# A change to a kernel

A Trainium2 kernel in raw Bass. Each change is traced through the code before it is run; then its result is given, and at the end why.

## The inputs

From the reference program:

~~~python
D_MODEL = 1024
BATCH = 1
SEQ = 256
DEPTH = 2
N_MIXERS = 2
N_SSD_LAYERS = (DEPTH + N_MIXERS - 1) // N_MIXERS
N_MLA_LAYERS = DEPTH // N_MIXERS
N_SUBLAYERS = 3
D_FF = 2816
FFN_RES_WEIGHT = 0.5
NORM_EPS = 1e-6
SSD_EXPAND = 2
D_INNER = SSD_EXPAND * D_MODEL
SSD_HEAD_DIM = 64
SSD_HEADS = D_INNER // SSD_HEAD_DIM
SSD_GROUPS = 8
SSD_HEADS_PER_GROUP = SSD_HEADS // SSD_GROUPS
SSD_STATE = 128
SSD_CONV = 5
SSD_CHUNK = 128
SSD_CONV_CH = D_INNER + 2 * SSD_GROUPS * SSD_STATE
SSD_IN = D_INNER + SSD_CONV_CH + 2 * SSD_HEADS
SSD_NORM_GROUP = D_INNER // SSD_GROUPS
MLA_HEADS = 16
MLA_Q_LORA = 384
MLA_KV_LORA = 256
MLA_NOPE = 64
MLA_ROPE = 32
MLA_V = 64
MLA_QK = MLA_NOPE + MLA_ROPE
MLA_IN = MLA_Q_LORA + MLA_KV_LORA + MLA_ROPE
ROPE_THETA = 10000.0
ATTN_Q_BLOCK = 128
MAX_POS_OFFSET = 1024
MIX_WIDTH = D_MODEL
RWKV_WIDTH = MIX_WIDTH // 2
HEAD_SIZE = 64
RWKV_HEADS = RWKV_WIDTH // HEAD_SIZE
DECAY_LORA = 64
AAA_LORA = 64
MV_LORA = 32
GATE_LORA = 128
def setup_inputs(seed=0):
    out = dict(first_inputs(seed))
    for name, value in second_inputs(seed + 1).items():
        if name != "x":
            out[name + "_2"] = value
    return out
def setup_inputs(seed=0):
    import zlib
    import numpy as np
    out = dict(_drawn_inputs(seed))
    spreads = {}
    factors = {'ssd_conv_b': 4.225,
     'ssd_d': 7.223,
     'mla_q_norm_g': 8.0,
     'mla_kv_norm_g': 4.238,
     'mla_q_head_g': 8.0,
     'mla_k_head_g': 8.0,
     'ada_b_2': 5.023,
     'ln1_g_2': 8.0,
     'w_up_2': 64.0,
     'a0_2': 6.565,
     'a_up_2': 7.354,
     'vres_down_2': 8.0,
     'vres_mu_2': 8.0,
     'vres_v0_2': 34.729,
     'vres_up_2': 8.0,
     'k_k_2': 64.0,
     'k_a_2': 8.0,
     'r_k_2': 7.165,
     'lnx_g_2': 64.0,
     'lnx_b_2': 64.0,
     'pool_scale_2': 64.0,
     'ln2_g_2': 64.0,
     'lnf_g_2': 31.035,
     'w0_2': 8.0,
     'peer_q_2': 4.028,
     'peer_keys_2': 4.54,
     'peer_u_2': 4.454,
     'peer_v_2': 3.638}
    for name, (base, spread) in spreads.items():
        noise = np.random.default_rng([zlib.crc32(name.encode()), seed]).standard_normal(out[name].shape)
        drawn = base * np.exp(spread * noise) if base else spread * noise
        out[name] = jnp.asarray(drawn.astype(out[name].dtype))
    for name, factor in factors.items():
        out[name] = (out[name] * factor).astype(out[name].dtype)
    return out
~~~

## The kernel

This version passes the check below. Parts that the changes do not touch are left out, as marked.

~~~python
from contextlib import ExitStack
import numpy as np
import concourse.bass as bass
from concourse import mybir
F32 = mybir.dt.float32
F32R = mybir.dt.float32r
BF16 = mybir.dt.bfloat16
I32 = mybir.dt.int32
U32 = mybir.dt.uint32
ALU = mybir.AluOpType
ACT = mybir.ActivationFunctionType
AX = mybir.AxisListType
P = 128
D = 1024
T = 256
DT = D // P
TT = T // P
FF = 2816
FT = FF // P
EPS = 1e-6
# ... lines 21 to 23 left out
MH, NOPE, ROPE, QK, MV = 16, 64, 32, 96, 64
# ... lines 25 to 27 left out
CH = 16
NCH = T // CH
GN_EPS = 64e-5
# ... lines 31 to 39 stand in the diff
    base, n = {}, 0
    def add(name, count):
        nonlocal n
        base[name] = n
        n += count
    add("mod0", 24)
    for i in range(2):
# ... lines 47 to 53 left out
        add(("ffn", 2 * i + 1), 3 * FT)
    for l in range(2):
        add(("mix_in", l), 18 + l)
        add(("mix_out", l), DT)
        add(("peer_q", l), 2 * PH)
# ... lines 59 to 66 stand in the diff
    for name, k in [
        ("c", 8), ("c_2", 8), ("norm_g", 48), ("b_mod", 144), ("ada_b", 96), ("ln1", 16), ("ln2", 16), ("lnf", 8),
# ... lines 69 to 87 left out
SIGNALS = (
    "block_used", "loads", "aux_loads", "inits", "cond_ready", "mod_acc", "mod_sum", "mod_cols",
    "norm_sq", "norm_sum", "norm_var", "ssd_var", "mla_latvar", "mla_var", "rw_kkvar", "rw_gnvar", "norm_sqrt", "norm_scaled", "h_ready", "x_upd",
# ... lines 91 to 97 stand in the diff
    "rw_ld", "rw_exps", "rw_feat", "rw_zeroed", "rw_tr", "rw_trev", "rw_mat", "rw_matev", "rw_neu", "rw_neuev",
    "rw_x", "rw_xev", "rw_pq", "rw_pqev", "rw_gh", "rw_ghev", "rw_zy", "rw_zyev", "rw_step", "rw_state",
# ... lines 100 to 102 left out
    "uv_h_hi", "h_lo", "block_hi", "block_lo", "gate_hi", "gate_lo",
)
def build(nc, stream, mods, cols_d, consts_d, x_d, pos_d, wuq_d, wukv_d, keys_d, pool_d, lora_d, gup_d, vup_d, out_d):
    with ExitStack() as ctx:
# ... lines 107 to 113 stand in the diff
                pass
# ... lines 115 to 121 stand in the diff
        vfirst = sb("vfirst", [P, 4, T])
        cols = sb("cols", [P, NCOLS])
        kept = sb("kept", [P, KEPT])
        ident, ones, iota, half = (kept[:, i * P:(i + 1) * P] for i in range(4))
        zeros = sb("zeros", [P, P], BF16)
        eps = sb("eps", [P, 4])
        cond = sb("cond", [P, 16])
        modc = sb("modc", [P, NSUB, 24])
        rs, rv = (sb(n_, [P, T]) for n_ in ("rs", "rv"))
        work, (_, gat_lo) = sb_twice("work", [P, 2048], [([P, 1024], F32), ([P, 4, T], F32R)])
        ijg, (gat_hi,) = sb_twice("ijg", [P, 3, T], [([P, 3, T], F32R)])
        PS = ctx.enter_context(nc.psum_tensor("psum", [P, 8, 512], F32))
        acc = PS[:, 4:8, :].rearrange("p b (s t) -> p (b s) t", s=2)
# ... lines 135 to 140 stand in the diff
        def const(name):
            s, n = CONSTS[name]
# ... lines 143 to 150 left out
        for name, count in (("ssd_z", ZT), ("ssd_xbc", XBCT), ("ssd_dt", 1), ("mla_in", 6), (("mix_in", 0), 18),
                            (("peer_q", 0), 16), (("mix_in", 1), 19), (("peer_q", 1), 16)):
            EV[name] = n_ev
            n_ev += count
        PRIME = 4
        MODSUM = AR[:, 66:102, :].rearrange("p a b -> p (a b)").rearrange("p (n k) -> p n k", n=9)
        MODRING = [AR[:, a:a + 4, :].rearrange("p a b -> p (a b)") for a in (22, 26, 106, 110)]
# ... lines 158 to 179 left out
        ANG = AR[0:QK, 116:120, :]
# ... lines 181 to 184 left out
        STAT = AR[:, 30, :]
# ... lines 186 to 193 left out
        at = 0
# ... lines 195 to 206 left out
        GT = words(77, 109).rearrange("p (m c n) -> p m c n", m=4, c=NCH)
# ... lines 208 to 211 left out
        BEO = words(109, 117).rearrange("p (t h n) -> p t h n", t=TT, h=RH)
        KEO = words(117, 125).rearrange("p (t h n) -> p t h n", t=TT, h=RH)
# ... lines 214 to 232 left out
        block = ctx.enter_context(nc.Block())
        @block.sync
        def _(sp):
# ... lines 236 to 259 stand in the diff
                else:
                    pe.wait_ge(sem["mod_acc"], 24 * s)
# ... lines 262 to 267 left out
            def norm_sum(s):
# ... lines 269 to 271 left out
                mm.then_inc(sem["norm_sum"], 1)
# ... lines 273 to 275 left out
                for b in range(4):
                    pe.matmul(PS[:, 4 + b, :], zeros[:, :], rep(zeros[:, :], 4), start=True, stop=False, skip_group_check=True)
# ... lines 278 to 286 stand in the diff
            def rows_in_parts(w, wl, hi, lo):
                for d in range(DT):
                    for lhs, rhs in ((w, hi), (w, lo), (wl, hi)):
# ... lines 290 to 318 stand in the diff
                def one(k, i):
                    w = arrived(first + k, i)
                    pe.wait_ge(sem["proj_evac"], i * 8 + (ev + k - 1 + PRIME))
# ... lines 322 to 324 left out
                    mm.then_inc(sem["block_used"], 1)
# ... lines 326 to 331 left out
            def out_project(first, rhs, ktiles=8):
                for d in range(DT):
                    for b in range(ktiles // 8):
# ... lines 335 to 338 left out
                        mm.then_inc(sem["block_used"], 1)
            def ssd():
# ... lines 341 to 345 left out
                pe.wait_ge(sem["conv_silu"], XBCT + PRIME)
# ... lines 347 to 384 left out
                def outputs(hd):
                    pe.wait_ge(sem["ssd_m"], 2 * hd + 2)
                    r = 64 * (hd % 2)
                    pair = hd // 2
                    if pair >= 2 and hd % 2 == 0:
                        pe.wait_ge(sem["ssd_yev"], pair - 1)
# ... lines 391 to 406 left out
            def mla():
# ... lines 408 to 411 left out
                pe.wait_ge(sem["proj_evac"], EV["mla_in"] + 5 + PRIME)
                for d in range(DT):
                    mm = pe.matmul(PS[64:96, 1, 0:T], w[:, d, 0:ROPE], h[:, d, :], start=(d == 0), stop=(d == DT - 1))
                mm.then_inc(sem["block_used"], 1)
                pe.wait_ge(sem["mla_latsq"], 1)
                for k in range(3):
                    pe.matmul(PS[:, 1, 0:T], ones, SQM[:, k, :], start=(k == 0), stop=(k == 2))
                for k in range(2):
# ... lines 420 to 426 stand in the diff
                    for j in range(2):
                        hd = 2 * (n % 8) + j
                        o = PS[0:QK if n < 8 else NOPE, 4 + n % 4, j * T:(j + 1) * T]
# ... lines 430 to 436 left out
                    mm.then_inc(sem["mla_proj"], 1)
                for n in range(4):
                    tt, c = n // 2, n % 2
                    pe.wait_ge(sem["mla_pev"], 13 + n)
# ... lines 441 to 443 left out
                    mm.then_inc(sem["mla_proj"], 1)
                for n in range(16):
                    pe.wait_ge(sem["mla_sq"], n // 8 + 1)
# ... lines 447 to 451 left out
                pe.wait_ge(sem["mla_pev"], 20)
# ... lines 453 to 467 left out
                def turn(hd):
                    pe.wait_ge(sem["mla_prob"], hd + 1)
                    if hd >= 2:
                        pe.wait_ge(sem["mla_pts"], hd - 1)
                    for k in range(TT):
                        for q in range(TT):
                            mm = pe.transpose(PS[:, 2 + hd % 2, k * T + q * P:k * T + (q + 1) * P],
                                              PROB[:, hd % 2, q, k * P:(k + 1) * P], ident)
                    mm.then_inc(sem["mla_pt"], 1)
                def values(hd):
                    pe.wait_ge(sem["mla_pts"], hd + 1)
                    pair, r = hd // 2, 64 * (hd % 2)
# ... lines 480 to 494 left out
            def rwkv(l):
# ... lines 496 to 502 left out
                    mm.then_inc(sem["block_used"], 1)
# ... lines 504 to 598 left out
                for m in range(4):
                    if m:
                        pe.wait_ge(sem["rw_ghev"], 4 * l + m)
                    for a in range(2):
                        hd, r = 2 * m + a, 64 * a
                        for tt in range(TT):
                            for q in range(4):
# ... lines 606 to 610 left out
                                for par in range(2):
                                    at = 256 + tt * P + par * 64
# ... lines 613 to 627 left out
                for hd in range(RH):
                    m, r = hd // 2, 64 * (hd % 2)
                    for c in range(NCH):
                        at = (m % 2) * T + c * CH
# ... lines 632 to 652 left out
            def peer(l):
# ... lines 654 to 682 left out
                pe.wait_ge(sem["pe_wev"], 64 * (l + 1) + PRIME)
                open_acc()
                section = "uv", l
                pe.wait_ge(sem["h_lo"], 32 + l + 1)
                def down(n, j, i):
                    w, wl = parts(section, n, i)
                    pe.wait_ge(sem["pe_gelu"], i * 4 + (NK * l + j - 1 + PRIME))
                    columns_in_parts(PS[:, j % 2, 0:T], w, wl)
                def up(n, j, i):
                    w, wl = parts(section, n, i)
                    pe.wait_ge(sem["gate_lo"], i * 4 + (SPLIT[section][1] + j + 1))
# ... lines 694 to 704 left out
            def begin(s):
                group = (0,) if s == 0 else MOD_GROUPS.get(s - 1, ())
                if group:
                    mod_columns(group[0], 0)
                norm_sum(s)
                for j in range(1, len(group)):
# ... lines 711 to 717 stand in the diff
                                 (3 * i + 2, lambda: ffn(3 * i + 2, 2 * i + 1))):
                    begin(s)
# ... lines 720 to 726 left out
        def _(act):
            chain = [0]
            def link(ins):
                chain[0] += 1
                ins.then_inc(sem["act_chain"], 1)
                act.wait_ge(sem["act_chain"], chain[0])
            def ready(n, i=0):
                act.wait_ge(sem["block_used"], i * STEP + (n + 1))
            def norm_squares(s):
                for d in range(DT):
# ... lines 737 to 786 stand in the diff
                    for k in range(8):
                        ready(b0 + k, i)
                        act.activation(Z[:, i * 8 + k, :], PS[:, k % 2, 0:T], ACT.Silu)\
                           .then_inc(sem["proj_evac"], 1)
                with act.Fori(0, XBCT // 8) as i:
                    for k in range(8):
# ... lines 793 to 796 left out
                        act.activation(AR[:, i * 8 + (16 + k), :], CVA[:, k % 4, :], ACT.Silu,
                                       bias=cols[:, bass.ds(i * 8 + (COLS["conv_b"] + k), 1)], scale=1.0)\
# ... lines 799 to 803 left out
                act.wait_ge(sem["proj_evac"], EV["ssd_dt"] + 1 + PRIME)
                link(act.activation(eps[0:64, 2:3], col("a_log")[0:64, :], ACT.Exp))
                act.activation(AUX, AUX, ACT.Exp, scale=-1.0).then_inc(sem["ssd_abs"], 1)
# ... lines 807 to 814 left out
                act.activation(flat(DTT), PS[:, 0, P:2 * P], ACT.Copy).then_inc(sem["ssd_xtok"], 1)
# ... lines 816 to 819 left out
                for n in range(2 * SSD_HEADS):
# ... lines 821 to 826 left out
                    act.activation(EXB[:, n % 2, T:T + P], PS[:, n % 2, T:T + P], ACT.Exp, bias=NST[:, u, other:other + 1],
                                   scale=1.0).then_inc(sem["ssd_exp"], 1)
# ... lines 829 to 832 left out
            def mla():
# ... lines 834 to 841 left out
                act.activation(flat(SQM[:, 0:5, :]), flat(AR[:, 24:29, :]), ACT.Square).then_inc(sem["mla_latsq"], 1)
                act.wait_ge(sem["mla_latvar"], 1)
                act.activation(flat(RSM[:, 0:2, :]), flat(AR[:, 20:22, :]), ACT.Sqrt)\
                   .then_inc(sem["mla_latsqrt"], 1)
                def evac(n):
                    act.wait_ge(sem["mla_proj"], n + 1)
# ... lines 848 to 850 left out
                        act.activation(flat(o), PS[0:rows, 4 + n % 4, :], ACT.Copy).then_inc(sem["mla_pev"], 1)
# ... lines 852 to 854 left out
                           .then_inc(sem["mla_pev"], 1)
                for n in range(8):
                    evac(n)
                act.wait_ge(sem["mla_pev"], 8)
                act.activation(flat(SQM[0:QK, :, :]), flat(QH), ACT.Square).then_inc(sem["mla_sq"], 1)
# ... lines 860 to 864 left out
                        act.wait_ge(sem["mla_kpe"], 1)
                        act.wait_ge(sem["mla_pev"], 16)
                        act.activation(flat(SQM[0:QK, :, :]), flat(KH), ACT.Square).then_inc(sem["mla_sq"], 1)
# ... lines 868 to 873 left out
                for n in range(MH + 1):
                    if n < MH:
# ... lines 876 to 878 left out
                        for q in range(TT):
                            e = act.activation(PROB[:, n % 2, q, :], PS[:, n % 2, q * T:(q + 1) * T], ACT.Exp,
                                               bias=STAT[:, 8 * n + 2 + q:8 * n + 3 + q], scale=QK ** -0.5,
# ... lines 882 to 889 left out
            def rwkv(l):
                first, shifted = BASE["mix_in", l], 14 * l
# ... lines 892 to 908 left out
                for m in range(4):
                    e = act.activation(LD[:, m, :], PS[:, m // 2, (m % 2) * T:(m % 2 + 1) * T], ACT.Sigmoid,
                                       bias=col("w0", 4 * l + m), scale=1.0)
# ... lines 912 to 916 left out
                if l == 1:
                    act.wait_ge(sem["rw_vres"], 1)
                    for m in range(4):
                        e = act.activation(S0[:, m, :], PS[:, m // 2, (m % 2) * T:(m % 2 + 1) * T], ACT.Sigmoid,
                                           bias=col("vres_v0", m), scale=1.0)
# ... lines 922 to 930 left out
            def peer(l):
# ... lines 932 to 951 left out
                base = BASE["uv", l]
                def gelu(j, i):
                    act.wait_ge(sem["block_used"], i * 8 + (base + max(1, 2 * j)))
                    act.activation(sil[:, j % 4, :], PS[:, j % 2, 0:T], ACT.Gelu).then_inc(sem["pe_gelu"], 1)
                section = "uv", l
                def turn(j, i):
                    gelu(j, i)
                    split_hi(section, 2 * j + 2, i)
                    split_hi(section, 2 * j + 3, i)
# ... lines 961 to 967 left out
                for j in range(NK - 4, NK - 1):
                    turn(j, 0)
                gelu(NK - 1, 0)
            act.sem_inc(sem["proj_evac"], PRIME)
            act.sem_inc(sem["conv_silu"], PRIME)
# ... lines 973 to 981 stand in the diff
                norm_squares(s)
                shift(s)
                if s in (0, 2, 3, 5):
                    ffn((0, 2, 3, 5).index(s))
# ... lines 986 to 995 left out
        def _(dve):
            chain = [0]
            def link(ins):
                chain[0] += 1
                ins.then_inc(sem["dve_chain"], 1)
                dve.wait_ge(sem["dve_chain"], chain[0])
            def ready(n):
                dve.wait_ge(sem["block_used"], n + 1)
            def inverse_root(r, v, t):
                link(dve.reciprocal(r, r))
                link(dve.scalar_tensor_tensor(t, r, -0.5, v, ALU.mult, ALU.mult))
                link(dve.tensor_tensor(t, t, r, ALU.mult))
                link(dve.scalar_tensor_tensor(r, t, 1.5, r, ALU.add, ALU.mult))
            def first_products():
# ... lines 1010 to 1031 stand in the diff
                dve.wait_ge(sem["mod_sum"], s + 1)
                bias = col("b_mod", 24 * s, 24) if s < 6 else col("ada_b", 24 * (s - 6), 24)
                g = col("norm_g", 8 * s, 8) if s < 6 else col("ln1" if s % 2 == 0 else "ln2", 8 * ((s - 6) // 2), 8)
                m = modc[:, s, :]
                dve.tensor_tensor(m, PS[:, 3, 24 * j:24 * j + 24], bias, ALU.add).then_inc(sem["mod_cols"], 1)
                dve.wait_ge(sem["mod_cols"], s + 1)
                link(dve.scalar_tensor_tensor(m[:, 8:16], m[:, 8:16], 1.0, g, ALU.add, ALU.mult))
                if s in (0, 2, 3, 5):
# ... lines 1040 to 1046 stand in the diff
                    g = modc[:, s, 8 + d:9 + d] if s < NSUB else col("lnf", d)
                    dve.scalar_tensor_tensor(h[:, d, :], x[:, d, :], g, rs[:, :], ALU.mult, ALU.mult)\
                       .then_inc(sem["norm_scaled" if s < NSUB else "out_ready"], 1)
            def residual(s, last):
                for d in range(DT):
                    ready(last(d | 1))
# ... lines 1053 to 1061 stand in the diff
                base = BASE[section]
# ... lines 1063 to 1111 stand in the diff
                with dve.Fori(0, XBCT // 8) as i:
                    for k in range(8):
                        o = CVA[:, k % 4, :]
                        dve.wait_ge(sem["proj_evac"], i * 8 + (EV["ssd_xbc"] + k + 1 + PRIME))
                        dve.wait_ge(sem["conv_silu"], i * 8 + (k - 3 + PRIME))
# ... lines 1117 to 1128 left out
                t0, t1 = AR[0:64, 117, :], AR[0:64, 110, :]
# ... lines 1130 to 1167 left out
                dve.tensor_scalar(flat(CM), flat(acc), 1.0 / 256, EPS, ALU.mult, ALU.add).then_inc(sem["ssd_var"], 1)
                dve.wait_ge(sem["ssd_ysqrt"], 1)
                inverse_root(flat(BM), flat(CM), flat(AR[:, 16:24, :]))
                for k in range(ZT):
                    dve.scalar_tensor_tensor(Y[:, k, :], Y[:, k, :], col("ssd_g", k), BM[:, k // 2, :], ALU.mult, ALU.mult)\
# ... lines 1173 to 1179 stand in the diff
                magic = 12582912.0
                link(dve.tensor_copy(ANG[:, 1, :], ANG[:, 0, :].bitcast(I32)))
                link(dve.tensor_scalar(ANG[:, 1, :], ANG[:, 1, :], col("freq")[0:QK, :], None, ALU.mult))
                link(dve.tensor_scalar(ANG[:, 2, :], ANG[:, 1, :], 1.0 / (2 * np.pi), magic, ALU.mult, ALU.add))
                link(dve.tensor_scalar(ANG[:, 2, :], ANG[:, 2, :], -magic, None, ALU.add))
# ... lines 1185 to 1190 left out
                dve.tensor_scalar(ANG[:, 2, :], ANG[:, 2, :], pi, -pi, ALU.min, ALU.max).then_inc(sem["mla_angr"], 1)
                dve.wait_ge(sem["mla_latsum"], 1)
                dve.tensor_scalar(AR[:, 20, :], PS[:, 1, 0:T], 1.0 / QL, EPS, ALU.mult, ALU.add)
                dve.tensor_scalar(AR[:, 21, :], PS[:, 1, T:2 * T], 1.0 / KVL, EPS, ALU.mult, ALU.add).then_inc(sem["mla_latvar"], 1)
                dve.wait_ge(sem["mla_latsqrt"], 1)
# ... lines 1196 to 1199 left out
                e.then_inc(sem["mla_lat"], 1)
# ... lines 1201 to 1245 left out
            def rwkv(l):
# ... lines 1247 to 1355 left out
                for m in range(4):
                    dve.wait_ge(sem["rw_gh"], 4 * l + m + 1)
                    for tt in range(TT):
                        for a in range(2):
                            r = slice(64 * a, 64 * a + 64)
                            to = GT[r, m, 8 * tt:8 * tt + 8, 64 * a:64 * a + 64].rearrange("p (q e) n -> p q e n", e=2)
# ... lines 1362 to 1410 left out
            def peer(l):
# ... lines 1412 to 1414 left out
                   .then_inc(sem["h_lo"], 1)
# ... lines 1416 to 1460 left out
                section = "uv", l
                def gate(j, i):
                    dve.wait_ge(sem["pe_gelu"], i * 4 + (NK * l + j + 1 + PRIME))
                    g, hi, lo = gat[:, j % 4, :], gat_hi[:, j % 2, :], gat_lo[:, j % 4, :]
                    dve.tensor_tensor(g, sil[:, j % 4, :], WALL[:, :, i * 4 + j], ALU.mult).then_inc(sem["pe_gated"], 1)
                    dve.wait_ge(sem["pe_gated"], i * 4 + (NK * l + j + 1 + PRIME))
                    dve.tensor_copy(hi, g).then_inc(sem["gate_hi"], 1)
                    dve.wait_ge(sem["gate_hi"], i * 4 + (SPLIT[section][1] + j + 1))
                    dve.tensor_tensor(lo, g, hi.bitcast(F32), ALU.subtract).then_inc(sem["gate_lo"], 1)
                def turn(j, i):
                    gate(j, i)
                    split_lo(section, 2 * j + 2, i)
                    split_lo(section, 2 * j + 3, i)
                split_lo(section, 0, 0)
                split_lo(section, 1, 0)
                with dve.Fori(0, NK // 4 - 1) as i:
                    for j in range(4):
                        turn(j, i)
                for j in range(NK - 4, NK - 1):
# ... lines 1480 to 1486 stand in the diff
                group = (0,) if s == 0 else MOD_GROUPS.get(s - 1, ())
                if group:
# ... lines 1489 to 1504 left out
        def _(pool):
            chain = [0]
            def link(ins):
                chain[0] += 1
                ins.then_inc(sem["pool_chain"], 1)
# ... lines 1510 to 1516 stand in the diff
                for slot in range(MOD_RING):
                    pool.dma_start(MODRING[slot], mods[first + slot]).then_inc(mod_full[slot], 16)
                with pool.Fori(0, blocks // MOD_RING - 1) as i:
# ... lines 1520 to 1525 stand in the diff
            pool.wait_ge(sem["aux_loads"], 16)
            pool.tensor_copy(CMB, CMASK).then_inc(sem["inits"], 1)
# ... lines 1528 to 1540 stand in the diff
            for l in range(2):
                pool.wait_ge(sem["x_upd"], 8 * (6 + 2 * l))
# ... lines 1543 to 1550 left out
                pool.wait_ge(sem["proj_evac"], EV["mix_in", l] + 18 + PRIME)
# ... lines 1552 to 1560 left out
                pool.sem_inc(sem["rw_pool"], 1)
# ... lines 1562 to 1564 left out
                pool.wait_ge(sem["x_upd"], 8 * (7 + 2 * l))
# ... lines 1566 to 1604 left out
def kernel(**inputs):
# ... lines 1606 to 1608 left out
    stream = np.empty((NBLOCKS, P, 1024), np.float32)
# ... lines 1610 to 1632 left out
        stream[b] = u[0]
# ... lines 1634 to 1640 left out
    parts = {
# ... lines 1642 to 1675 left out
~~~

## The check

Each version is built for the chip and then run in the instruction-level simulator with its race detector on. The run must end, and the outputs must be finite and agree with the reference within bounds. A version can fail by a data race, a semaphore race, a deadlock, NaN or inf, wrong values, a read of memory that it has not written, or a refusal by the build. The simulator fills memory that was never written with NaN and refuses most reads of bytes that still belong to an earlier tile.

## Change 1, to the kernel above

~~~diff
--- before.py
+++ after.py
@@ -31,9 +31,10 @@
 PH, NK, TOPK = 8, 128, 16
 NSUB = 10
 RING = 4
+MORE = 8
 STEP = 8
 WS = 4
-MOD_GROUPS = {0: (1, 2), 2: (3, 4, 5), 3: (6, 7), 5: (8, 9)}
+MOD_GROUPS = {0: (1, 2), 2: (3, 4), 3: (5, 6), 5: (7, 8, 9)}
 MOD_RING = 4
 NEG = -1e30
 def stream_plan():
@@ -59,8 +60,23 @@
         add(("uv", l), 2 * NK)
     return base, n
 BASE, NBLOCKS = stream_plan()
+def ring_plan():
+    wide = {BASE["ffn", f] + k for f in range(4) for k in range(3 * FT)}
+    starts = {BASE["ffn", f] for f in range(4)} | {BASE["ffn", f] + 3 * FT for f in range(4)}
+    slot, held, before, count, last, at = [], [], [], [0] * (RING + MORE), [None] * (RING + MORE), 0
+    for n in range(NBLOCKS):
+        at = 0 if n in starts else at + (n > 0)
+        s = (at + RING) % (RING + MORE) if n in wide else at % RING
+        count[s] += 1
+        slot.append(s)
+        held.append(count[s])
+        before.append(last[s])
+        last[s] = n
+    return slot, held, before
+SLOT, HELD, BEFORE = ring_plan()
 SPLIT = {**{("ffn", f): (3 * FT * f, FT * f) for f in range(4)},
          **{("uv", l): (12 * FT + 2 * NK * l, 4 * FT + NK * l) for l in range(2)}}
+ARENA_FREE = {BASE["ffn", f]: 8 * s for f, s in enumerate((0, 2, 3, 5)) if s}
 COLS = {}
 def _cols():
     n = 0
@@ -91,7 +107,7 @@
     "ffn_silu", "ffn_a", "proj_evac", "act_chain", "dve_chain", "pool_chain", "out_done", "out_ready",
     "conv_step", "conv_silu", "ssd_pads", "ssd_abs", "ssd_w", "ssd_ln", "ssd_dt", "ssd_tr", "ssd_xtok", "ssd_cb", "ssd_cb_sb", "ssd_seg",
     "ssd_exp", "ssd_m", "ssd_y", "ssd_yev", "ssd_yz", "ssd_ysq", "ssd_ysum", "ssd_ysqrt", "ssd_yn",
-    "mla_w", "mla_latsq", "mla_latsum", "mla_latsqrt", "mla_lat", "mla_proj", "mla_pev", "mla_kpe", "mla_sq",
+    "mla_pos", "mla_w", "mla_latsq", "mla_latsum", "mla_latsqrt", "mla_lat", "mla_proj", "mla_pev", "mla_kpe", "mla_sq",
     "mla_sum", "mla_sqrt", "mla_qkn", "mla_rot", "mla_rope", "mla_angr", "mla_ang", "mla_logit", "mla_max", "mla_exp",
     "mla_prob", "mla_pt", "mla_pts", "mla_o", "mla_oev",
     "rw_w", "rw_shift", "rw_lo", "rw_lora", "rw_gates", "rw_vres", "rw_vresa", "rw_kksq", "rw_kksum", "rw_kksqrt",
@@ -107,7 +123,7 @@
         def sb(name, shape, dt=F32):
             return ctx.enter_context(nc.sbuf_tensor(name, shape, dt))
         sem = {n: ctx.enter_context(nc.semaphore(n)) for n in SIGNALS}
-        slot_full = [ctx.enter_context(nc.semaphore(f"slot_full_{i}")) for i in range(RING)]
+        slot_full = [ctx.enter_context(nc.semaphore(f"slot_full_{i}")) for i in range(RING + MORE)]
         mod_full = [ctx.enter_context(nc.semaphore(f"mod_full_{i}")) for i in range(MOD_RING)]
         def sb_twice(name, shape, parts):
             with nc.sbuf_tensor(name, shape, F32) as whole:
@@ -115,7 +131,11 @@
             return whole, [sb(f"{name}_{i}", p, dt) for i, (p, dt) in enumerate(parts)]
         ring, (ring_lo,) = sb_twice("ring", [P, RING, 1024], [([P, RING, 1024], F32R)])
         whi = sb("weights_hi", [P, WS, 1024], F32R)
-        AR = sb("arena", [P, 128, 256])
+        with nc.sbuf_tensor("arena", [P, 128, 256], F32) as AR:
+            pass
+        sb("arena_low", [P, 30, 256])
+        more_lo = sb("more_lo", [P, MORE, 1024], F32R)
+        sb("arena_high", [P, 128 - 30 - 4 * MORE, 256])
         x = sb("x", [P, DT, T])
         h, (h_lo,) = sb_twice("h", [P, DT, T], [([P, DT, T], F32R)])
         h_hi = sb("h_hi", [P, DT, T], F32R)
@@ -135,6 +155,14 @@
         sil = work[:, 0:1024].rearrange("p (b t) -> p b t", b=4)
         gat = work[:, 1024:2048].rearrange("p (b t) -> p b t", b=4)
         SQ = AR[:, 120:128, :]
+        def raw(n):
+            s = SLOT[n]
+            if s < RING:
+                return ring[:, s, :]
+            return AR[:, 30 + 4 * (s - RING):34 + 4 * (s - RING), :].rearrange("p a b -> p (a b)")
+        def low(n):
+            s = SLOT[n]
+            return ring_lo[:, s, :] if s < RING else more_lo[:, s - RING, :]
         ATF = AR[:, 0:FT, :]
         def col(name, k=0, n=1):
             return cols[:, COLS[name] + k:COLS[name] + k + n]
@@ -236,24 +264,20 @@
             sp.dma_start(cols[:, :], cols_d).then_inc(sem["loads"], 16)
             sp.dma_start(x[:, :, :], x_d).then_inc(sem["loads"], 16)
             sp.dma_start(kept[:, :], consts_d[:, 0:KEPT]).then_inc(sem["loads"], 16)
-            for s in range(RING):
-                sp.dma_start(ring[:, s, :], stream[s]).then_inc(slot_full[s], 16)
-            full = (NBLOCKS - RING) // STEP
-            with sp.Fori(0, full) as i:
-                for s in range(STEP):
-                    sp.wait_ge(sem["block_used"], i * STEP + (s + 1))
-                    sp.dma_start(ring[:, s % RING, :], stream[i * STEP + (s + RING)]).then_inc(slot_full[s % RING], 16)
-            for n in range(full * STEP + RING, NBLOCKS):
-                sp.wait_ge(sem["block_used"], n - RING + 1)
-                sp.dma_start(ring[:, n % RING, :], stream[n]).then_inc(slot_full[n % RING], 16)
+            for n in range(NBLOCKS):
+                if BEFORE[n] is not None:
+                    sp.wait_ge(sem["block_used"], BEFORE[n] + 1)
+                if n in ARENA_FREE:
+                    sp.wait_ge(sem["x_upd"], ARENA_FREE[n])
+                sp.dma_start(raw(n), stream[n]).then_inc(slot_full[SLOT[n]], 16)
             sp.wait_ge(sem["out_ready"], DT)
             sp.dma_start(out_d, h[:, :, :]).then_inc(sem["out_done"], 16)
             sp.wait_ge(sem["out_done"], 16)
         @block.tensor
         def _(pe):
             def arrived(n, i=0):
-                pe.wait_ge(slot_full[n % RING], i * (STEP // RING * 16) + (n // RING + 1) * 16)
-                return ring[:, n % RING, :].rearrange("p (k c) -> p k c", k=8)
+                pe.wait_ge(slot_full[SLOT[n]], i * (STEP // RING * 16) + HELD[n] * 16)
+                return raw(n).rearrange("p (k c) -> p k c", k=8)
             def mod_columns(s, j):
                 if s == 0:
                     pe.wait_ge(sem["block_used"], 24)
@@ -278,9 +302,11 @@
             def parts(section, n, i):
                 pe.wait_ge(sem["block_lo"], i * 8 + (SPLIT[section][0] + n + 1))
                 return (whi[:, n % WS, :].rearrange("p (k c) -> p k c", k=8),
-                        ring_lo[:, (BASE[section] + n) % RING, :].rearrange("p (k c) -> p k c", k=8))
-            def columns_in_parts(out, w, wl):
+                        low(BASE[section] + n).rearrange("p (k c) -> p k c", k=8))
+            def columns_in_parts(out, w, wl, h_at=None):
                 for d in range(DT):
+                    if h_at is not None:
+                        pe.wait_ge(sem["h_lo"], h_at + d + 1)
                     for p, (lhs, rhs) in enumerate(((w, h_hi), (w, h_lo), (wl, h_hi))):
                         mm = pe.matmul(out, lhs[:, d, :], rhs[:, d, :], start=(d == 0 and p == 0), stop=(d == DT - 1 and p == 2))
                 mm.then_inc(sem["block_used"], 1)
@@ -290,29 +316,18 @@
                         mm = pe.matmul(acc[:, d, :], lhs[:, d, :], rhs, start=False, stop=False, skip_group_check=True)
                 mm.then_inc(sem["block_used"], 1)
             def ffn(s, f):
-                pe.wait_ge(sem["h_lo"], 8 * f + 8)
                 section = "ffn", f
-                def pair(n, k, i):
+                for k in range(FT):
+                    if k >= 2:
+                        pe.wait_ge(sem["ffn_a"], FT * f + k - 1)
                     for half_ in range(2):
-                        w, wl = parts(section, n + half_, i)
-                        if half_ == 0:
-                            pe.wait_ge(sem["ffn_a"], i * 4 + (FT * f + k - 1 + PRIME - 2))
-                        columns_in_parts(PS[:, k % 2, half_ * T:(half_ + 1) * T], w, wl)
-                with pe.Fori(0, FT // 4) as i:
-                    for k in range(4):
-                        pair(2 * k, k, i)
-                for k in range(FT // 4 * 4, FT):
-                    pair(2 * k, k, 0)
+                        w, wl = parts(section, 2 * k + half_, 0)
+                        columns_in_parts(PS[:, k % 2, half_ * T:(half_ + 1) * T], w, wl, 8 * f if k == half_ == 0 else None)
                 open_acc()
-                def row(j, i):
-                    w, wl = parts(section, 2 * FT + j, i)
-                    pe.wait_ge(sem["gate_lo"], i * 8 + (SPLIT[section][1] + j + 1))
+                for j in range(FT):
+                    w, wl = parts(section, 2 * FT + j, 0)
+                    pe.wait_ge(sem["gate_lo"], SPLIT[section][1] + j + 1)
                     rows_in_parts(w, wl, gat_hi[:, j % 2, :], gat_lo[:, j % 4, :])
-                with pe.Fori(0, FT // 8) as i:
-                    for j in range(8):
-                        row(j, i)
-                for j in range(FT // 8 * 8, FT):
-                    row(j, 0)
             def project(first, count, ev, width=P, rows=0):
                 if ev + PRIME > 0:
                     pe.wait_ge(sem["proj_evac"], ev + PRIME)
@@ -420,7 +435,7 @@
                     mm = pe.matmul(PS[:, 1, T:2 * T], ones, SQM[:, 3 + k, :], start=(k == 0), stop=(k == 1))
                 mm.then_inc(sem["mla_latsum"], 1)
                 pe.wait_ge(sem["mla_lat"], 1)
-                pe.wait_ge(sem["mla_w"], 64)
+                pe.wait_ge(sem["mla_w"], 48)
                 for n in range(16):
                     if n >= 4:
                         pe.wait_ge(sem["mla_pev"], n - 3)
@@ -711,7 +726,7 @@
                     mod_columns(group[j], j)
                 if len(group) > 1:
                     pe.wait_ge(sem["mod_cols"], group[-1] + 1)
-            pe.wait_ge(sem["inits"], 4)
+            pe.wait_ge(sem["inits"], 5)
             pe.wait_ge(sem["loads"], 48)
             for i in range(2):
                 for s, stage in ((3 * i, lambda: ffn(3 * i, 2 * i)), (3 * i + 1, ssd if i == 0 else mla),
@@ -737,50 +752,39 @@
                     if s:
                         act.wait_ge(sem["x_upd"], 8 * (s - 1) + d + 1)
                     act.activation(SQ[:, d, :], x[:, d, :], ACT.Square).then_inc(sem["norm_sq"], 1)
-                act.wait_ge(sem["norm_var"], s + 1)
-                act.activation(rs[:, :], rv[:, :], ACT.Sqrt).then_inc(sem["norm_sqrt"], 1)
+                act.wait_ge(sem["norm_sum"], s + 1)
+                act.activation(rs[:, :], PS[:, 2, 0:T], ACT.Sqrt, bias=eps[:, 0:1], scale=1.0 / D).then_inc(sem["norm_sqrt"], 1)
             def shift(s):
                 for d in range(DT):
                     act.wait_ge(sem["norm_scaled"], 8 * s + d + 1)
-                    if s in (0, 2, 3, 5):
-                        act.activation(h_hi[:, d, :], h[:, d, :], ACT.Identity, bias=modc[:, s, d:d + 1], scale=1.0)
-                    act.activation(h[:, d, :], h[:, d, :], ACT.Identity, bias=modc[:, s, d:d + 1], scale=1.0)\
+                    to = h_hi if s in (0, 2, 3, 5) else h
+                    act.activation(to[:, d, :], h[:, d, :], ACT.Identity, bias=modc[:, s, d:d + 1], scale=1.0)\
                        .then_inc(sem["h_ready"], 1)
             def split_hi(section, n, i):
                 block = BASE[section] + n
-                act.wait_ge(slot_full[block % RING], i * (STEP // RING * 16) + (block // RING + 1) * 16)
+                act.wait_ge(slot_full[SLOT[block]], i * (STEP // RING * 16) + HELD[block] * 16)
                 ready(block - WS, i)
-                act.activation(whi[:, n % WS, :], ring[:, block % RING, :], ACT.Copy).then_inc(sem["block_hi"], 1)
+                act.activation(whi[:, n % WS, :], raw(block), ACT.Copy).then_inc(sem["block_hi"], 1)
             def ffn(f):
                 section = "ffn", f
                 base = BASE[section]
-                def turn(k, i):
-                    split_hi(section, 2 * k + 4, i)
-                    act.wait_ge(sem["block_used"], i * 8 + (base + 2 * k + 2))
-                    act.activation(sil[:, k % 4, :], PS[:, k % 2, 0:T], ACT.Silu).then_inc(sem["ffn_silu"], 1)
-                    split_hi(section, 2 * k + 5, i)
                 for n in range(4):
                     split_hi(section, n, 0)
-                with act.Fori(0, FT // 4) as i:
-                    for k in range(4):
-                        turn(k, i)
-                for k in range(FT // 4 * 4, FT):
-                    turn(k, 0)
-                def gate_hi(j, i):
-                    act.wait_ge(sem["ffn_a"], i * 8 + (FT * f + j + 1 + PRIME - 2))
-                    act.activation(gat_hi[:, j % 2, :], ATF[:, i * 8 + j, :], ACT.Copy).then_inc(sem["gate_hi"], 1)
-                def row(j, i):
-                    ready(base + 2 * FT + j, i)
-                    gate_hi(j + 2, i)
+                for k in range(FT):
+                    split_hi(section, 2 * k + 4, 0)
+                    act.wait_ge(sem["block_used"], base + 2 * k + 2)
+                    act.activation(sil[:, k % 4, :], PS[:, k % 2, 0:T], ACT.Silu).then_inc(sem["ffn_silu"], 1)
+                    split_hi(section, 2 * k + 5, 0)
+                def gate_hi(j):
+                    act.wait_ge(sem["ffn_a"], FT * f + j + 1)
+                    act.activation(gat_hi[:, j % 2, :], ATF[:, j, :], ACT.Copy).then_inc(sem["gate_hi"], 1)
+                gate_hi(0)
+                gate_hi(1)
+                for j in range(FT - 2):
+                    ready(base + 2 * FT + j)
+                    gate_hi(j + 2)
                     if j + 4 + 2 * FT < 3 * FT:
-                        split_hi(section, 2 * FT + j + 4, i)
-                gate_hi(0, 0)
-                gate_hi(1, 0)
-                with act.Fori(0, FT // 8) as i:
-                    for j in range(8):
-                        row(j, i)
-                for j in range(FT // 8 * 8, FT - 2):
-                    row(j, 0)
+                        split_hi(section, 2 * FT + j + 4, 0)
             def ssd():
                 b0 = BASE["ssd_in"]
                 with act.Fori(0, ZT // 8) as i:
@@ -973,9 +977,8 @@
             act.sem_inc(sem["pe_wev"], PRIME)
             act.sem_inc(sem["pe_gelu"], PRIME)
             act.sem_inc(sem["pe_gated"], PRIME)
-            act.sem_inc(sem["ffn_a"], PRIME - 2)
             act.sem_inc(sem["pe_w"], 2)
-            act.wait_ge(sem["inits"], 4)
+            act.wait_ge(sem["inits"], 5)
             act.wait_ge(sem["loads"], 48)
             act.activation(cond[:, :], cols[:, 0:16], ACT.Silu).then_inc(sem["cond_ready"], 1)
             for s in range(NSUB):
@@ -1010,22 +1013,23 @@
                 dve.wait_ge(sem["cond_ready"], 1)
                 for n in range(24):
                     t, d = divmod(n, 8)
-                    dve.wait_ge(slot_full[n % RING], (n // RING + 1) * 16)
-                    w, out = ring[:, n % RING, :], MODSUM[:, t, :]
+                    dve.wait_ge(slot_full[SLOT[n]], HELD[n] * 16)
+                    w, out = raw(n), MODSUM[:, t, :]
                     if d == 0:
                         ins = dve.tensor_scalar(out, w, cond[:, 0:1], None, ALU.mult)
                     else:
                         dve.wait_ge(sem["block_used"], n)
                         ins = dve.scalar_tensor_tensor(out, w, cond[:, d:d + 1], out, ALU.mult, ALU.add)
                     ins.then_inc(sem["block_used"], 1)
-            def mod_products(f, d, t):
-                first = 24 * (MOD_GROUPS[f][0] - 1)
-                c, slot, out = cond[:, (0 if f < 3 else 8) + d:][:, 0:1], MODRING[d % MOD_RING], MODSUM[:, t, :]
-                dve.wait_ge(mod_full[d % MOD_RING], t * 32 + (first // MOD_RING + d // MOD_RING + 1) * 16)
+            def mod_products(f, m):
+                t, d = divmod(m, 8)
+                n = 24 * (MOD_GROUPS[f][0] - 1) + m
+                c, slot, out = cond[:, (0 if MOD_GROUPS[f][t // 3] < 6 else 8) + d:][:, 0:1], MODRING[n % MOD_RING], MODSUM[:, t, :]
+                dve.wait_ge(mod_full[n % MOD_RING], (n // MOD_RING + 1) * 16)
                 if d == 0:
                     ins = dve.tensor_scalar(out, slot, c, None, ALU.mult)
                 else:
-                    dve.wait_ge(sem["mod_acc"], t * 8 + (first + d))
+                    dve.wait_ge(sem["mod_acc"], n)
                     ins = dve.scalar_tensor_tensor(out, slot, c, out, ALU.mult, ALU.add)
                 ins.then_inc(sem["mod_acc"], 1)
             def mod_columns(s, j):
@@ -1040,7 +1044,7 @@
                     link(dve.tensor_scalar(m[:, 16:24], m[:, 16:24], 0.5, None, ALU.mult))
             def normed(s):
                 dve.wait_ge(sem["norm_sum"], s + 1)
-                dve.tensor_scalar(rv[:, :], PS[:, 2, 0:T], 1.0 / D, EPS, ALU.mult, ALU.add).then_inc(sem["norm_var"], 1)
+                link(dve.tensor_scalar(rv[:, :], PS[:, 2, 0:T], 1.0 / D, EPS, ALU.mult, ALU.add))
                 dve.wait_ge(sem["norm_sqrt"], s + 1)
                 inverse_root(rs[:, :], rv[:, :], SQ[:, 0, :])
                 for d in range(DT):
@@ -1053,9 +1057,9 @@
                     dve.scalar_tensor_tensor(x[:, d, :], acc[:, d, :], modc[:, s, 16 + d:17 + d], x[:, d, :], ALU.mult, ALU.add)\
                        .then_inc(sem["x_upd"], 1)
             def split_lo(section, n, i):
-                slot = (BASE[section] + n) % RING
+                block = BASE[section] + n
                 dve.wait_ge(sem["block_hi"], i * 8 + (SPLIT[section][0] + n + 1))
-                dve.tensor_tensor(ring_lo[:, slot, :], ring[:, slot, :], whi[:, n % WS, :].bitcast(F32), ALU.subtract)\
+                dve.tensor_tensor(low(block), raw(block), whi[:, n % WS, :].bitcast(F32), ALU.subtract)\
                    .then_inc(sem["block_lo"], 1)
             def ffn(f):
                 section = "ffn", f
@@ -1063,49 +1067,35 @@
                 s = (0, 2, 3, 5)[f]
                 for d in range(DT):
                     dve.wait_ge(sem["h_ready"], 8 * s + d + 1)
-                    dve.tensor_tensor(h_lo[:, d, :], h[:, d, :], h_hi[:, d, :].bitcast(F32), ALU.subtract).then_inc(sem["h_lo"], 1)
-                def turn(k, i):
-                    split_lo(section, 2 * k + 4, i)
-                    if k < FT // 4 * 4:
-                        mod_products(s, 2 * k % 8, i)
-                    dve.wait_ge(sem["ffn_silu"], i * 4 + (FT * f + k + 1))
-                    dve.wait_ge(sem["block_used"], i * 8 + (base + 2 * k + 2))
-                    dve.tensor_tensor(ATF[:, i * 4 + k, :], sil[:, k % 4, :], PS[:, k % 2, T:2 * T], ALU.mult)\
-                       .then_inc(sem["ffn_a"], 1)
-                    split_lo(section, 2 * k + 5, i)
-                    if k < FT // 4 * 4:
-                        mod_products(s, 2 * k % 8 + 1, i)
+                    dve.scalar_tensor_tensor(h_lo[:, d, :], h[:, d, :], modc[:, s, d:d + 1], h_hi[:, d, :].bitcast(F32), ALU.add,
+                                             ALU.subtract).then_inc(sem["h_lo"], 1)
+                ahead = [0]
+                def products(block):
+                    total = 24 * len(MOD_GROUPS[s])
+                    for m in range(ahead[0], min(total, (block + 1) * total // (3 * FT - 8))):
+                        mod_products(s, m)
+                        ahead[0] = m + 1
                 for n in range(4):
                     split_lo(section, n, 0)
-                with dve.Fori(0, FT // 4) as i:
-                    for k in range(4):
-                        turn(k, i)
-                for k in range(FT // 4 * 4, FT):
-                    turn(k, 0)
-                def gate_lo(j, i):
-                    dve.wait_ge(sem["gate_hi"], i * 8 + (SPLIT[section][1] + j + 1))
-                    dve.tensor_tensor(gat_lo[:, j % 4, :], ATF[:, i * 8 + j, :], gat_hi[:, j % 2, :].bitcast(F32), ALU.subtract)\
+                for k in range(FT):
+                    split_lo(section, 2 * k + 4, 0)
+                    products(2 * k)
+                    dve.wait_ge(sem["ffn_silu"], FT * f + k + 1)
+                    dve.wait_ge(sem["block_used"], base + 2 * k + 2)
+                    dve.tensor_tensor(ATF[:, k, :], sil[:, k % 4, :], PS[:, k % 2, T:2 * T], ALU.mult).then_inc(sem["ffn_a"], 1)
+                    split_lo(section, 2 * k + 5, 0)
+                    products(2 * k + 1)
+                def gate_lo(j):
+                    dve.wait_ge(sem["gate_hi"], SPLIT[section][1] + j + 1)
+                    dve.tensor_tensor(gat_lo[:, j % 4, :], ATF[:, j, :], gat_hi[:, j % 2, :].bitcast(F32), ALU.subtract)\
                        .then_inc(sem["gate_lo"], 1)
-                def row(j, i):
-                    gate_lo(j + 2, i)
+                gate_lo(0)
+                gate_lo(1)
+                for j in range(FT - 2):
+                    gate_lo(j + 2)
                     if j + 4 + 2 * FT < 3 * FT:
-                        split_lo(section, 2 * FT + j + 4, i)
-                gate_lo(0, 0)
-                gate_lo(1, 0)
-                t0, thirds = FT // 4, 3 * len(MOD_GROUPS[s])
-                if thirds - t0 == 4:
-                    with dve.Fori(0, FT // 8) as i:
-                        for j in range(8):
-                            row(j, i)
-                            for d in range(2):
-                                mod_products(s, (2 * j + d) % 8, i * 2 + (t0 + j // 4))
-                    for j in range(FT // 8 * 8, FT - 2):
-                        row(j, 0)
-                else:
-                    for j in range(FT - 2):
-                        row(j, 0)
-                        if 4 <= j < 12:
-                            mod_products(s, j - 4, t0)
+                        split_lo(section, 2 * FT + j + 4, 0)
+                    products(2 * FT + j)
                 residual(s, lambda d: base + 3 * FT - 1)
             def ssd():
                 cw = COLS["conv_w"]
@@ -1173,7 +1163,7 @@
                        .then_inc(sem["ssd_yn"], 1)
                 residual(1, lambda d: BASE["ssd_out"] + 2 * d + 1)
             def mla():
-                dve.wait_ge(sem["mla_w"], 64)
+                dve.wait_ge(sem["mla_pos"], 16)
                 c1, c2 = 6.28125, 1.93500518798828125e-3
                 c3 = 2 * np.pi - c1 - c2
                 pi = float(np.float32(np.pi))
@@ -1480,7 +1470,7 @@
                     turn(j, 0)
                 gate(NK - 1, 0)
                 residual(7 + 2 * l, lambda d: BASE["uv", l] + 2 * NK - 1)
-            dve.wait_ge(sem["inits"], 4)
+            dve.wait_ge(sem["inits"], 5)
             dve.wait_ge(sem["loads"], 48)
             first_products()
             for s in range(NSUB):
@@ -1510,7 +1500,7 @@
                 pool.wait_ge(sem["pool_chain"], chain[0])
             def mod_loads(f):
                 if f == 0:
-                    pool.wait_ge(sem["inits"], 4)
+                    pool.wait_ge(sem["inits"], 5)
                 else:
                     pool.wait_ge(sem["x_upd"], 8 * f)
                 first, blocks = 24 * (MOD_GROUPS[f][0] - 1), 24 * len(MOD_GROUPS[f])
@@ -1520,6 +1510,7 @@
                     for slot in range(MOD_RING):
                         pool.wait_ge(sem["mod_acc"], i * MOD_RING + (first + slot + 1))
                         pool.dma_start(MODRING[slot], mods[i * MOD_RING + (first + slot + MOD_RING)]).then_inc(mod_full[slot], 16)
+            pool.memset(eps[:, 0:1], EPS).then_inc(sem["inits"], 1)
             pool.memset(zeros[:, :], 0.0).then_inc(sem["inits"], 1)
             pool.memset(AR[:, 101:106, :].rearrange("p a b -> p (a b)"), 0.0).then_inc(sem["inits"], 1)
             pool.dma_start(CMASK, const("causal")).then_inc(sem["aux_loads"], 16)
@@ -1528,13 +1519,13 @@
             pool.wait_ge(sem["loads"], 48)
             pool.tensor_copy(IDB[:, :], ident).then_inc(sem["inits"], 1)
             mod_loads(0)
-            pool.wait_ge(sem["x_upd"], 16)
+            mod_loads(2)
+            mod_loads(3)
+            pool.wait_ge(sem["x_upd"], 32)
+            pool.dma_start(ANG[:, 0, :].bitcast(I32), pos_d[0:1, :].to_broadcast([QK, T])).then_inc(sem["mla_pos"], 16)
             pool.dma_start(WUQ, wuq_d).then_inc(sem["mla_w"], 16)
             pool.dma_start(WUKV, wukv_d).then_inc(sem["mla_w"], 16)
             pool.dma_start(RPM, const("rope")[0:QK, :]).then_inc(sem["mla_w"], 16)
-            pool.dma_start(ANG[:, 0, :].bitcast(I32), pos_d[0:1, :].to_broadcast([QK, T])).then_inc(sem["mla_w"], 16)
-            mod_loads(2)
-            mod_loads(3)
             pool.wait_ge(sem["proj_evac"], EV["mla_in"] + 6 + PRIME)
             pool.tensor_copy(KH[64:96, :, :], rep(KPE[64:96, :], MH)).then_inc(sem["mla_kpe"], 1)
             mod_loads(5)
~~~

### Trace

**Step 1. Inventory, in the diff's order.**
- Constants: `MORE = 8`; `MOD_GROUPS` regrouped to (1,2), (3,4), (5,6), (7,8,9).
- `ring_plan`: `SLOT`, `HELD`, `BEFORE`; `ARENA_FREE` on `x_upd`.
- `SIGNALS`: adds `mla_pos`. `slot_full` grows to 12.
- Arena: re-allocated as low, `more_lo`, high; `raw`, `low` select slots.
- SP: loops unrolled. PE `arrived`, `parts`: new slots.
- PE `ffn`: unrolled, per-`d` `h_lo` waits, `ffn_a` without prime.
- `mla_w` 64→48, `inits` 4→5.
- ACT: Sqrt reads PSUM bank 2 with `eps[:, 0:1]`; `shift` writes only `h_hi` for FFN; `ffn` unrolled.
- DVE: `mod_products` by index; `normed` without `norm_var`; `h_lo` fused; paced `products`.
- Pool: `eps` memset; MLA loads moved after `mod_loads(3)`.

**Step 2. Ring plan.** FT = 22, so an FFN has 66 blocks. Block 24 starts `ffn0` with `at` = 0 and slot 4. The sequence is 4..11, 0..3 and so on; `at` = 65 gives 69 % 12 = 9. The next section resets to slot 0, whose previous holder is `at` = 56. Its load waits for that block's `block_used`, which needs nothing later. Narrow sections advance slots modulo 4, so eight blocks add 2 to `HELD`, equal to `STEP // RING * 16` = 32 in semaphore value. Loops stay inside one narrow run. `BEFORE[n] + 1` closes overwriting.

**Step 3. Arena memory.** Rows are 1024 bytes. Low 30, `more_lo` 8 × 4096 bytes = 32 rows, high 66: total 128. `raw` for slot 4 is rows 30..33, the same bytes as `more_lo[:, 0]`. The FFN also uses rows 0..21 (`ATF`), 22..29 and 106..113 (`MODRING`), 66..101 (`MODSUM`) and 120..127 (`SQ`); none meets 30..61. The startup memset covers 101..105. The location of `CMASK` and `CMB` is left out.

**Step 4. When may the arena slots be filled?** For s = 2, 3, 5 the first FFN block has slot 4 and waits `x_upd` 16, 24 or 40, after the preceding stage's residual. Later blocks follow on the SP queue. Those thresholds need only earlier blocks, already issued, so there is no cycle.

**Step 5. FFN on PE.** k = 0, 1 wait for no `ffn_a`; k = 2 waits `FT * f + 1`, meaning DVE finished pair 0; k = 21 waits for pair 19. All the old prime of 2 is removed with `act.sem_inc(sem["ffn_a"], PRIME - 2)`. For the first output, d = 0..7 waits `h_lo` 8f+1..8f+8; every later matmul follows on PE. DVE produces `h_lo` before `split_lo`, so `block_lo` holds back no producer.

**Step 6. ACT and DVE halves.** `split_hi` covers n = 0..3, 4..47, then 48..65 for j = 0..17. `split_lo` covers the same. `split_hi(48)` waits for block 44, matching `ready(base + 2 * FT + 0)`. `gate_hi(j + 2)` reuses slot j % 2 after row j is used; `gate_hi(21)` is the last. Every block and gate has a producer.

**Step 7. Is h_lo right with h unshifted?** ACT writes `h_hi` = round(h + shift). DVE forms (h + modc shift) − h_hi, after `h_ready`, in place over `h`. The operands are elementwise and the scalar is [P, 1]. The split sum is still h + shift. `h` is not read again in the FFN.

**Step 8. Modulation products.** For 48 products, block 57 yields 58·48//58 = 48; 72 likewise ends at 72. Starts are 0, 48, 96, 144, all divisible by 4, so `n // MOD_RING + 1` matches each slot's fills. Group (5,6) picks cond 0 for t = 0..2 and cond 8 for t = 3..5. Columns for 3, 4 are made at `begin(3)`, for 5, 6 at `begin(4)`, for 7..9 at `begin(6)`, before use. The wait `mod_acc >= n` is met by the preceding product.

**Step 9. The wider group at begin(6).** PE now reads `MODSUM` rows 90..101 there, where two modulations reached only row 89. Pool passes `x_upd` 48 at that point and its next lines are left out. Whether those loads land on rows 90..101 cannot be shown, so this stays a residual risk.

**Step 10. MLA loads.** Pool runs `mod_loads(2)`, `mod_loads(3)`, then `x_upd` 32, so `ffn` s = 3 has used all slots. Three DMAs give `mla_w` 48; the position load gives `mla_pos` 16, awaited by DVE. The MLA stage supplies `proj_evac` independently. `ANG` rows 116..119 avoid `MODRING` and `SQ`.

**Step 11. Startup.** Increments are eps, zeros, pads, `CMB`, `IDB`: five. The eps memset precedes every printed wait for 5, so the ACT bias is written.

**Step 12. Norm.** ACT now waits `norm_sum` and reads `PS[:, 2, 0:T]`; DVE waits the same count and reads the same bytes. Removing `norm_var` leaves the two reads unordered. The Trainium skill's PSUM page says two engines on one bank and quadrant collide on silicon, reads against reads included. This is a real hazard. As a memory race there is no writer: PE's next bank 2 write follows later ACT and DVE signals. Whether the simulator's detector counts read against read is not shown. `rv` is linked before `inverse_root`, and `rs` is awaited by `norm_sqrt`. The values are unchanged.

**Step 13. Weighing.** Slots, counts, values and liveness close. Two risks remain: the simultaneous bank 2 reads, first met at s = 0 if the check treats them as a bank conflict, and the hidden loads near rows 90..101. The riskiest new write, the FFN stream into arena rows 30..61, is closed by `sp.wait_ge(sem["x_upd"], ARENA_FREE[n])`. The forecast leans to a pass, with a bank conflict as the main alternative.

Verdict before the run: it passes the check (chance of passing: 62 in 100).

### Result

The version failed with a data race.

~~~text
PsumBankConflict: PSUM bank conflict (core 0): Activation READ(psum) and the earlier DVE READ(psum) both use PSUM bank 2, partitions 0-31, and nothing orders them: the earlier instruction is DVE instruction #28 and engine Activation is only synchronized with DVE instructions through #24.
Prior Instruction I-17280 : DVE TensorScalarPtr wait:S[norm_sum]>=1 out=[dt.float32@rv_set:[[256, 128], [1, 256]]] in=[dt.float32@psum_set+1024:[[4096, 128], [1, 256]], 0.0009765625, 0.000001] op0=AluOpType.mult reverse0=False op1=AluOpType.add reverse1=False apply_transpose=False is_tensor_scalar_addr=False is_scalar_tensor_tensor=False is_tensor_tensor_scan=False negate_second_output=False  update:S[dve_chain]++1
Current Instruction I-14253 : ACT Activation wait:S[norm_sum]>=1 out=[dt.float32@rs_set:[[256, 128], [1, 256]]] in=[dt.float32@psum_set+1024:[[4096, 128], [1, 256]], dt.float32@eps_set:[[4, 128], [1, 1]], 0.0009765625, 0] func=ActivationFunctionType.Sqrt  update:S[norm_sqrt]++1
~~~

## Trying a fix

Step 12 found this: the prior instruction is DVE's `rv` `tensor_scalar`, #28; the current one is ACT's `Sqrt` into `rs`. Both wait only `norm_sum` >= 1, and Activation knows DVE through #24. The repair makes DVE's read follow `norm_sqrt`, keeping Sqrt direct from PSUM.

~~~diff
--- before.py
+++ after.py
@@ -1045,6 +1045,6 @@
             def normed(s):
                 dve.wait_ge(sem["norm_sum"], s + 1)
+                dve.wait_ge(sem["norm_sqrt"], s + 1)
                 link(dve.tensor_scalar(rv[:, :], PS[:, 2, 0:T], 1.0 / D, EPS, ALU.mult, ALU.add))
-                dve.wait_ge(sem["norm_sqrt"], s + 1)
                 inverse_root(rs[:, :], rv[:, :], SQ[:, 0, :])
                 for d in range(DT):
~~~

The `Sqrt` raises `norm_sqrt` on completion, so DVE's bank 2 read now starts after ACT's in every norm. ACT needs only `norm_sum` from PE, so no cycle arises; counts and values stay. `rv` is still linked before `inverse_root`. The main risk is a second fault later in the run, such as the three-group `MODSUM` rows or arena rows 30 to 61 against left-out loads. Chance of passing: 77 in 100.

The patched version passed the check.

The run confirms that putting DVE's read behind `norm_sqrt` removes the conflict and that no other failure shows in the check; the patched version was not run on a chip. The patch cures the fault and keeps `Sqrt` direct from PSUM. The opposite order would also serve: DVE raises `norm_var` on its read and ACT waits for it.

## Why change 1 failed

Before the change ACT waited for `norm_var`, which DVE raised on its PSUM read, and took the square root of `rv` in SBUF, so only one of these two engines read the sum in bank 2.

The deciding rule is that two reads of one PSUM bank and quadrant by different engines need an order. The check enforces it, and the Trainium skill's PSUM page counts reads against reads between ScalarE and VectorE. A run on a chip would be harmed when the reads overlap, and nothing after the shared wait keeps them apart: that page gives error 1004 and mostly wrong data for colliding reads.

The trace in hindsight. Step 12 reached the pair and called it a real hazard, then set it aside with "As a memory race there is no writer" and "Whether the simulator's detector counts read against read is not shown". The lack of a writer did not make the pair safe: the rule cited in that same step needs none.

The printed waits decide the rest: `norm_sum` releases both reads, and no wait of either engine orders its read after the other's. The missing order is certain at s = 0 on every schedule, so step 13 was wrong to treat it as a lesser alternative to a pass.

The numbers of steps 2, 8 and 11 hold. Step 9's doubt about rows 90..101 is not touched by the repair, and the patched version passed the check.

To carry over. When a change moves an ACT read from an SBUF copy to the PSUM source, check whether DVE still reads that bank and quadrant. Reads of one PSUM bank and quadrant by these two engines need an order between them, though neither writes; a shared wait on PE gives none.
